# A change to a kernel

A Trainium2 kernel in raw Bass. Each change is traced through the code before it is run; then its result is given, and at the end why.

## The inputs

From the reference program:

~~~python
D_MODEL = 1024
BATCH = 1
SEQ = 512
DEPTH = 2
DEC_BATCH = 8
DEC_SEQ = 4
PAST_LEN = 2048
PAGE_SIZE = 128
HEAD_DIM = 64
EPS = 1e-6
ROPE_THETA = 10000.0
NEG_INF = -1e30
BIG = 1e9
FOX_HEADS = 8
FOX_WIDTH = FOX_HEADS * HEAD_DIM
FOX_QBLOCK = 128
FOX_GATE_BIAS = 4.0
POOL_WINDOWS = (2, 4, 8, 16)
POOL_GROUPS = len(POOL_WINDOWS)
POOL_WIDTH = D_MODEL - FOX_WIDTH
POOL_GROUP_CH = POOL_WIDTH // POOL_GROUPS
POOL_BUF = max(POOL_WINDOWS) - 1
AB_IN = 3 * FOX_WIDTH + FOX_HEADS + POOL_WIDTH
NSA_HEADS = D_MODEL // HEAD_DIM
NSA_KV_HEADS = 4
NSA_KV_WIDTH = NSA_KV_HEADS * HEAD_DIM
NSA_BRANCHES = 3
NSA_IN = NSA_HEADS * HEAD_DIM + 6 * NSA_KV_WIDTH + NSA_BRANCHES * NSA_HEADS
CMP_BLOCK = 32
CMP_STRIDE = 16
CMP_HIDDEN = 256
SEL_BLOCK = 64
SEL_TOPK = 16
WINDOW = 512
NSA_QBLOCK = 32
D_FF = ((8 * D_MODEL + 3 * 256 - 1) // (3 * 256)) * 256
N_AB = (DEPTH + 1) // 2
N_NSA = DEPTH // 2
kernel_name = 'fox_pool_nsa_adaln_decoder_step'
~~~

The reference program's inputs, by name, type and shape:

~~~text
x_prompt: float32 [1, 512, 1024]
x_sample: float32 [8, 4, 1024]
cache_fox_k: float32 [1, 160, 128, 8, 64]
cache_fox_v: float32 [1, 160, 128, 8, 64]
cache_fox_logf: float32 [1, 160, 128, 8]
state_pool: float32 [1, 8, 15, 512]
cache_nsa_kc: float32 [1, 160, 128, 4, 64]
cache_nsa_vc: float32 [1, 160, 128, 4, 64]
cache_nsa_ks: float32 [1, 160, 128, 4, 64]
cache_nsa_vs: float32 [1, 160, 128, 4, 64]
state_nsa_kw: float32 [1, 8, 512, 4, 64]
state_nsa_vw: float32 [1, 8, 512, 4, 64]
page_table: int32 [8, 16]
c_prompt: float32 [1, 1024]
c_sample: float32 [8, 1024]
w_mod: float32 [2, 1024, 6144]
b_mod: float32 [2, 6144]
norm_mix: float32 [2, 1024]
norm_ffn: float32 [2, 1024]
w_up: float32 [2, 1024, 5632]
w_down: float32 [2, 2816, 1024]
ab_w_in: float32 [1, 1024, 2056]
ab_b_fgate: float32 [1, 8]
ab_q_norm: float32 [1, 64]
ab_k_norm: float32 [1, 64]
ab_pool_map: float32 [1, 4, 128, 128]
ab_pool_scale: float32 [1, 512]
ab_w_out: float32 [1, 1024, 1024]
nsa_w_in: float32 [1, 1024, 2608]
nsa_b_gate: float32 [1, 48]
nsa_q_norm: float32 [1, 64]
nsa_k_norm: float32 [1, 3, 64]
nsa_cmp_pos_k: float32 [1, 32, 64]
nsa_cmp_w1_k: float32 [1, 2048, 256]
nsa_cmp_w2_k: float32 [1, 256, 64]
nsa_cmp_pos_v: float32 [1, 32, 64]
nsa_cmp_w1_v: float32 [1, 2048, 256]
nsa_cmp_w2_v: float32 [1, 256, 64]
nsa_w_out: float32 [1, 1024, 1024]
~~~

## The kernel

This version passes the check below. Parts that the changes do not touch are left out, as marked.

~~~python
from contextlib import ExitStack, contextmanager
import numpy as np
import concourse.bass as bass
from concourse import mybir
F32 = mybir.dt.float32
I32 = mybir.dt.int32
U32 = mybir.dt.uint32
F32R = mybir.dt.float32r
ALU = mybir.AluOpType
ACT = mybir.ActivationFunctionType
AX = mybir.AxisListType
ds = bass.ds
# ... lines 13 to 15 left out
TP = 512
NB = 8
TS = 4
# ... lines 19 to 21 left out
PT_TILES = TP // P
PAST = 2048
PAGE = 128
HD = 64
# ... lines 26 to 29 left out
FH = 8
# ... lines 31 to 45 left out
CONST = 6 * P + 2 * NT + 4 * RUN + PT_TILES * NCMP_P + 1 + NSEL + NS + 1
def meal_tile(tile):
    return tile[:, 0:512], tile[:, 512:].rearrange("p (s n) -> p s n", n=2048)
def take(engine, semaphore, value=1):
    engine.wait_ge(semaphore, value)
    engine.sem_clear(semaphore)
class Chain:
    def __init__(self, engine, semaphore):
        self.engine, self.semaphore = engine, semaphore
    def __call__(self, instruction):
        instruction.then_inc(self.semaphore, 1)
        self.engine.wait_ge(self.semaphore, 1)
        self.engine.sem_clear(self.semaphore)
class Kernel:
# ... lines 60 to 64 left out
    def stage(self):
# ... lines 66 to 68 left out
        with ExitStack() as held:
# ... lines 70 to 72 left out
            def sem(name):
                made.append(held.enter_context(nc.semaphore(f"{name}_{number}")))
                return made[-1]
# ... lines 76 to 88 left out
    def setup(self, early_sem):
        nc, i = self.nc, self.i
        self.ps = self.top.enter_context(nc.psum_tensor("ps", [P, 8, 512], F32))
        ps = self.ps
# ... lines 93 to 97 left out
        self.ident, self.bd, self.rot, self.after, self.dmask = (part(P) for _ in range(5))
# ... lines 99 to 114 left out
        self.pages = self.keep("pages", [1, NB * PAST // PAGE], I32)
        self.n_pages = i["cache_fox_k"].shape[0]
# ... lines 117 to 119 left out
        with self.stage() as (sb, sem):
# ... lines 121 to 124 left out
            silu, tr, xev, dc = sem("silu"), sem("tr"), sem("xev"), sem("dc")
            work = self.mod_work("mod", sem, *meal_tile(sb("Wmod", [P, 512 + 8 * 2048])), [(0, 0)], [(4, 6)])
            n_vec = 15
            with nc.Block() as block:
                @block.sync
                def _(sp):
                    sp.dma_start(self.pages[:, :], i["page_table"].rearrange("(o b) n -> o (b n)", o=1)).then_inc(vec_in, 16)
# ... lines 132 to 210 left out
    def mod_work(self, name, sem, MR, W, rounds, banks):
        d = dict(rounds=rounds, banks=banks, slots=W.shape[1], W=W, MR=MR)
        d["full"] = [sem(f"{name}_full{n}") for n in range(d["slots"])]
        return d | {x: sem(f"{name}_{x}") for x in ("used", "rows", "turned", "added")}
    def mod_load(self, engine, d, n):
        (l, r), k, s = d["rounds"][n // KD], n % KD, n % d["slots"]
        if n >= d["slots"]:
            engine.wait_ge(d["used"], n - d["slots"] + 1)
        engine.dma_start(d["W"][:, s, :], self.i["w_mod"][l, k * P:(k + 1) * P, r * 2048:(r + 1) * 2048]).then_inc(d["full"][s], 16)
    def mod_bite(self, pe, d, n):
        i, k, s = n // KD, n % KD, n % d["slots"]
        pe.wait_ge(d["full"][s], 16 * (n // d["slots"] + 1))
# ... lines 223 to 226 left out
    def mod_rows(self, act, d, i):
# ... lines 228 to 230 left out
        self.nc.scalar.copy(d["MR"], self.ps[:, d["banks"][i][0], :]).then_inc(d["rows"], 1)
    def mod_turn(self, pe, d, i):
        pe.wait_ge(d["rows"], i + 1)
# ... lines 234 to 244 left out
    def norm_tiles(self, sb, sem, l, which, spare):
        mod = self.mod
        S, V, R = spare + [sb(x, [P, NT])[:, :] for x in ("S", "V", "R")[len(spare):]]
# ... lines 248 to 253 left out
        nc, X, H, s = self.nc, self.X, self.H, n["sem"]
# ... lines 255 to 273 left out
        pe.wait_ge(n["sem"]["total"], 1)
        for half in range(2):
            last = self.nc.tensor.matmul(self.ps[:, half, 0:HALF], self.ones, n["S"][:, half * HALF:(half + 1) * HALF], start=True, stop=True)
        last.then_inc(n["sem"]["ms"], 1)
# ... lines 278 to 283 left out
        nc, ps, X, H, s = self.nc, self.ps, self.X, self.H, n["sem"]
        V, R, S, A, sh = n["V"], n["R"], n["S"], n["A"], n["sh"]
# ... lines 286 to 327 left out
    def linear(self, name, w, K, blocks, x=None, out=None, residual=None, norm=None, first=None, meal=None, more=None, beside=None):
        nc, ps = self.nc, self.ps
# ... lines 330 to 332 left out
        with self.stage() as (sb, sem):
# ... lines 334 to 338 left out
            full = [sem(f"w_full{s}") for s in range(raw_slots)]
# ... lines 340 to 344 left out
            dc, x_high, x_cut, slices = sem("dc"), sem("x_high"), sem("x_cut"), sem("w_slices")
# ... lines 346 to 348 left out
            with nc.Block() as block:
                @block.sync
                def _(sp):
                    def load(j, part):
                        s = part % raw_slots
                        sp.dma_start(RAW[:, s, :, :], w[part * KL * P:(part + 1) * KL * P, ds(j * 256, 256)]
                                     .rearrange("(k p) n -> p k n", p=P)).then_inc(full[s], 16)
# ... lines 356 to 380 left out
                            pe.wait_ge(n_["sem"]["x_cut"], k + 2)
# ... lines 382 to 498 left out
    def swiglu(self, l, meal=None, more=None):
        nc, ps, H = self.nc, self.ps, self.H
        up = self.i["w_up"][l].rearrange("(k p) (u n) -> p k u n", p=P, u=2)
        down = self.i["w_down"][l]
        with self.stage() as (sb_a, sem_a):
# ... lines 504 to 506 left out
            with self.stage() as (sb, sem):
# ... lines 508 to 511 left out
                full = [sem(f"up_w_full{u}") for u in range(2)]
# ... lines 513 to 517 left out
                silu_done, silu_used, dc = sem("silu_done"), sem("silu_used"), sem("dc")
                used = [sem(f"pair_used{s}") for s in range(2)]
                with nc.Block() as block:
                    @block.sync
                    def _(sp):
                        def load(c, u):
                            sp.dma_start(RAW[:, u, :, :], up[:, :, u, ds(c * P, P)]).then_inc(full[u], 16)
# ... lines 525 to 549 left out
                            pe.wait_ge(n_["sem"]["x_cut"], k + 2)
# ... lines 551 to 613 left out
        nc, ps, X = self.nc, self.ps, self.X
# ... lines 615 to 655 left out
        self.norm = norm["sem"]
        self.WF, self.WP, self.FB = sb("WF", [P, KD, FH]), sb("WP", [P, KD, 32]), sb("FB", [FH, 1])
        self.LT, self.TOT, self.SAME = sb("LT", [P, 5, FH]), sb("TOT", [P, NB]), sb("SAMEf", [P, 32])
# ... lines 659 to 675 left out
        nc, ps, k_ = self.k.nc, self.k.ps, self.k
# ... lines 677 to 699 left out
        nc, ps = self.k.nc, self.k.ps
# ... lines 701 to 710 left out
        nc, ps, k = self.k.nc, self.k.ps, self.k
# ... lines 712 to 755 left out
        self.norm = norm["sem"]
# ... lines 757 to 766 left out
        nc, ps, M = self.k.nc, self.k.ps, self.M
# ... lines 768 to 792 left out
        nc, ps, M, G = self.k.nc, self.k.ps, self.M, self.G
# ... lines 794 to 810 left out
class Mixers(Kernel):
    def head_norm(self, PT, tiles, rope, loads=None, meal=None):
        nc, ps, CT = self.nc, self.ps, self.CT
        N = len(tiles)
        J = (N + 3) // 4
# ... lines 816 to 818 left out
        with self.stage() as (sb, sem):
            SQ = sb("SQ", [P, RING, NT])
            V, R, T = sb("V", [P, NT]), sb("R", [P, NT]), sb("T", [P, NT])
            SUM, SPREAD, SAME = sb("SUM", [P, J, 32]), sb("SPREAD", [P, J, P]), sb("SAMEh", [P, 32])
            if rope:
                ROT, TA, TB = sb("ROT", [P, len(gains), P]), sb("TA", [P, 3, NT]), sb("TB", [P, 2, NT])
            made, sq, summed, v, ln, r, root, turned, b_done, rows, spread, scaled, added, dc = (sem("hn_" + n) for n in (
                "made", "sq", "summed", "v", "ln", "r", "root", "turned", "b", "rows", "spread", "scaled", "added", "dc"))
# ... lines 827 to 830 left out
            with nc.Block() as block:
# ... lines 832 to 836 left out
                def _(act):
                    for t, (c, _) in enumerate(tiles):
                        if t >= RING:
                            act.wait_ge(summed, t // RING)
# ... lines 841 to 848 left out
                def _(pe):
                    def sums(j):
# ... lines 851 to 856 left out
                        last.then_inc(summed, 1)
                    def turn(t):
                        c, g = tiles[t]
                        if t >= 2:
                            pe.wait_ge(b_done, t - 1)
                        for h in range(2):
                            last = nc.tensor.matmul(ps[:, 2 + 2 * (t % 2) + h, 0:HALF], ROT[:, gains.index(g), :], PT[:, c, h * HALF:(h + 1) * HALF],
                                                    start=True, stop=True)
                        last.then_inc(turned, 1)
                    pe.wait_ge(made, 1)
                    for j in range(J):
                        for t in range(2 * j, 2 * j + 2 if rope else 0):
                            turn(t)
                        sums(j)
                    for t in range(2 * J, N if rope else 0):
                        turn(t)
# ... lines 873 to 875 left out
                    for t in range(N):
# ... lines 877 to 884 left out
                        last.then_inc(spread, 1)
                @block.vector
                def _(dve):
                    link = Chain(dve, dc)
                    def find_roots():
                        dve.wait_ge(summed, J)
# ... lines 891 to 896 left out
                    def cosine(t):
# ... lines 898 to 900 left out
                        nc.vector.scalar_tensor_tensor(TA[:, t % 3, :], PT[:, c, :], CT[:, g:g + 1], self.cos, ALU.mult, ALU.mult).then_inc(rows, 1)
# ... lines 902 to 904 left out
                    link(nc.vector.tensor_reduce(SAME[:, :], self.ident.rearrange("p (a r) -> p r a", a=4), AX.X, ALU.add))
# ... lines 906 to 908 left out
                    link(nc.vector.tensor_copy(SPREAD[:, :, :].rearrange("p j (e d) -> p j e d", e=2),
                                               SAME[:, 0:2 * J].rearrange("p (j e) -> p j e", e=2).unsqueeze(3).to_broadcast([P, J, 2, HD])))
                    dve.sem_inc(made, 1)
                    if rope:
                        cosine(0)
                        for t, (c, _) in enumerate(tiles):
# ... lines 915 to 925 left out
                            dve.wait_ge(rows, t + 1)
# ... lines 927 to 932 left out
                    for t, (c, g) in enumerate(tiles):
                        dve.wait_ge(spread, t + 1)
# ... lines 935 to 941 left out
    def to_tokens(self, PT, first, n, TOK, ring):
        nc, ps = self.nc, self.ps
        with self.stage() as (sb, sem):
            tr, ev = sem("tok_tr"), [sem("tok_ev_act"), sem("tok_ev_dve")]
            units = [(t, q) for t in range(5) for q in range(n // 4)]
            def evacuated(engine, u):
                engine.wait_ge(ev[0], (u + 1) // 2)
                if u >= 2:
                    engine.wait_ge(ev[1], u // 2)
            def copy(engine, start):
                for u in range(start, len(units), 2):
                    t, q = units[u]
                    w = P if t < 4 else NS
                    engine.wait_ge(tr, u + 1)
# ... lines 956 to 976 left out
    def store_tokens(self, sp, TOK, stores, st):
        o, count = self.o, 0
        for name, c, width, row in stores:
            sp.dma_start(o[name + "_p"][0, 0].rearrange("(t p) h d -> p t (h d)", p=P), TOK[:, 0:4, c:c + width]).then_inc(st, 16)
            rows = o[name + "_s"][0].rearrange("b t h d -> b t (h d)")
            for b in range(NB if row else 1):
                if row:
                    sp.dma_start(rows[b, row:row + TS, :], TOK[b * TS:(b + 1) * TS, 4, c:c + width]).then_inc(st, 16)
                else:
                    sp.dma_start(rows.rearrange("b t f -> (b t) f"), TOK[0:NS, 4, c:c + width]).then_inc(st, 16)
            count += 1 + (NB if row else 1)
        sp.wait_ge(st, 16 * count)
    def pooling(self, PT, meal):
        nc, ps, i, o, H = self.nc, self.ps, self.i, self.o, self.H
        EX, NE = POOLW[-1] - 1, POOLW[-1] - 1 + TS
        with self.stage() as (sb, sem):
# ... lines 993 to 996 left out
            ld, tr, ev, mm, st, dc, dd = (sem("pl_" + n) for n in ("ld", "tr", "ev", "mm", "st", "dc", "d"))
            with nc.Block() as block:
# ... lines 999 to 1037 left out
                def _(dve):
                    link = Chain(dve, dc)
# ... lines 1040 to 1070 left out
class Attention(Mixers):
    def prompt_tiles(self, sb, sem, n_units, key_slots):
# ... lines 1073 to 1076 left out
        names = ("consts", "queries", "q_high", "keys", "scores", "maxima", "bank_read", "turned", "out_act", "out_dve", "valued", "combined",
                 "added", "dc")
        return T, {n: sem("pa_" + n) for n in names}
    def prompt_attention(self, T, sems, groups, heads, keysets, outs, setup_dve, store):
        nc, ps = self.nc, self.ps
        QS, P3, PTB, NM, RC, O, T2, ID, MASK, KT, PC = (T[n] for n in ("QS", "P3", "PTB", "NM", "RC", "O", "T", "ID", "MASK", "KT", "PC"))
        S_BANKS, T_BANK, O_BANK = 4, 4, 6
        TURN, COPY, PV, COMBINE, LAG = 2, 3, 4, 6, 9
# ... lines 1085 to 1107 left out
        for k, K in enumerate(keysets):
# ... lines 1109 to 1111 left out
            at = max(0, first_use["k", k] - 6, 0 if before is None else last_use["k", before] + 1)
            key_at.setdefault(at, []).append(k)
        keys_made = [k for at in sorted(key_at) for k in key_at[at]]
# ... lines 1115 to 1123 left out
        with nc.Block() as block:
# ... lines 1125 to 1128 left out
            def _(pe):
                pe.wait_ge(sems["consts"], 1)
                for step in range(steps):
# ... lines 1132 to 1135 left out
                    if kind == "unit":
# ... lines 1137 to 1140 left out
                        if first_use["q", G["head"]] == step:
                            pe.wait_ge(sems["queries"], G["head"] + 1)
# ... lines 1143 to 1153 left out
                        last.then_inc(sems["scores"], 1)
                    elif kind == "out":
# ... lines 1156 to 1161 left out
                        last.then_inc(sems["scores"], 1)
# ... lines 1163 to 1189 left out
            def _(act):
                for step in range(steps):
# ... lines 1192 to 1211 left out
                    elif kind == "out":
                        act.wait_ge(sems["scores"], made[step] + 1)
                        nc.scalar.copy(outs[n], ps[:, made[step] % S_BANKS, :]).then_inc(sems["bank_read"], 1)
            @block.vector
            def _(dve):
                link = Chain(dve, sems["dc"])
# ... lines 1218 to 1221 left out
                for step in range(steps):
                    for k in key_at.get(step, ()):
# ... lines 1224 to 1226 left out
                        if key_before[k] is not None:
                            dve.wait_ge(sems["scores"], made[key_before[k]] + 1)
# ... lines 1229 to 1242 left out
                    if kind == "unit":
                        dve.wait_ge(sems["scores"], made[step] + 1)
# ... lines 1245 to 1247 left out
                    if n is not None and units[n][1] == PT_TILES - 1:
                        g = units[n][0]
                        G = groups[g]
                        rows = ps[:, O_BANK + g % 2, 0:PT_TILES * (HD + 1)].rearrange("p (i x) -> p i x", x=HD + 1)
                        dve.wait_ge(sems["valued"], n + 1)
                        share = RC[:, g % 2, :]
                        link(nc.vector.reciprocal(share, rows[:, :, HD]))
                        if G["gate"] is not None:
                            link(nc.vector.tensor_tensor(share, share, G["gate"], ALU.mult))
                        if G["first"]:
                            if G["chunk"] >= 2:
                                dve.wait_ge(sems["scores"], made[out_place[G["chunk"] - 2]] + 1)
# ... lines 1260 to 1264 left out
                        nc.vector.tensor_tensor(dst, rows[:, :, 0:HD], share.unsqueeze(2).to_broadcast([P, PT_TILES, HD]),
                                                ALU.mult).then_inc(sems["combined"], 1)
            @block.gpsimd
            def _(pool):
                placed = summed = 0
                for step in range(steps):
                    for h in query_at.get(step, ()):
                        own, other, src = heads[h]["own"], heads[h]["other"], heads[h]["src"]
                        if h >= 4:
                            pool.wait_ge(sems["scores"], made[last_use["q", h - 4]] + 1)
                        if summed:
                            pool.wait_ge(sems["added"], summed)
                        if placed:
                            pool.wait_ge(sems["queries"], placed)
# ... lines 1279 to 1281 left out
                        nc.gpsimd.tensor_tensor(QS[other, h % 4, :], src, QS[own, h % 4, :].bitcast(F32), ALU.subtract).then_inc(sems["queries"], 1)
                    n = unit_of(step, COMBINE)
                    if n is not None and units[n][1] == PT_TILES - 1 and not groups[units[n][0]]["first"]:
# ... lines 1285 to 1288 left out
                        if summed:
                            pool.wait_ge(sems["added"], summed)
                        if placed:
                            pool.wait_ge(sems["queries"], placed)
                        summed = adds[g]
# ... lines 1294 to 1327 left out
    def fox_decode(self, QN, VN, NC, EP, first):
        nc, ps, i, H = self.nc, self.ps, self.i, self.H
        R = FH * TS
        PAGES = PAST // PAGE
        QUARTERS = 4
        PER = PAGES // QUARTERS
        v_pages = i["cache_fox_v"][0].rearrange("n t h d -> n t (h d)")
        S_BANK, NEW, TURN, TURN_NEW, OUT, HEADS, STATS = (0, 1), 2, 3, 4, 5, 6, 7
        with self.stage() as (sb, sem):
            KP, VP = sb("KP", [P, 2, PAGES, 512]), sb("VP", [P, 2, PAGES, 512])
            QBA = sb("QBA", [P, NB, 4 * R])
            PR, PN = sb("PR", [P, 512]), sb("PN", [R, NS])
            SN, NM, RS = sb("SN", [R, NS]), sb("NM", [P, 3]), sb("RS", [P, 2])
            PTT, PTN = sb("PTT", [P, 512]), sb("PTN", [NS, R])
            LEAST, ROW, W = sb("LEAST", [1, R]), sb("ROW", [1, P]), sb("W", [P, 3])
# ... lines 1343 to 1386 stand in the diff
                        for hp in range(4):
                            for a in range(QUARTERS):
                                last = nc.tensor.matmul(ps[a * R:(a + 1) * R, S_BANK[s], :], QBA[:, b, hp * R:(hp + 1) * R],
                                                        KP[:, s, PER * a:PER * (a + 1), hp * P:(hp + 1) * P], start=(hp == 0), stop=(hp == 3),
                                                        skip_group_check=True)
                            for n in range(PER if hp == 0 else 0):
                                for a in range(QUARTERS):
# ... lines 1394 to 1422 stand in the diff
                        act.wait_ge(maxima, b + 1)
                        if b:
                            act.wait_ge(turned, b)
                        nc.scalar.activation(PR[:, :], ps[:, S_BANK[b % 2], :], ACT.Exp, bias=NM[:, 2:3], accum_out=RS[:, 0:1])
                        nc.scalar.activation(PN[:, :], SN[:, :], ACT.Exp, bias=NM[0:R, 2:3], accum_out=RS[0:R, 1:2]).then_inc(probs, 1)
                        act.wait_ge(row_ready, b + 1)
                        nc.scalar.activation(ROW[:, :], ROW[:, :], ACT.Exp).then_inc(row_exp, 1)
                        act.wait_ge(turned, b + 1)
                        if b:
                            act.wait_ge(pv, b)
                        nc.scalar.copy(PTT[:, :], ps[:, TURN, :])
                        nc.scalar.copy(PTN[:, :], ps[0:NS, TURN_NEW, 0:R]).then_inc(turned_out, 1)
                @block.vector
                def _(dve):
                    link = Chain(dve, dc)
                    nc.vector.memset(QBA[:, :, :], 0.0)
                    nc.vector.memset(RS[:, :], 0.0)
                    link(nc.vector.tensor_reduce(SAME[:, 0:R], self.ident.rearrange("p (a r) -> p r a", a=QUARTERS), AX.X, ALU.add))
                    nc.vector.tensor_copy(SAME[:, R:].rearrange("p (a r) -> p a r", r=R), SAME[:, 0:R].unsqueeze(1).to_broadcast([P, QUARTERS - 1, R]))
                    link(nc.vector.memset(NM[:, :], NEG))
                    for hp in range(4):
                        for e in range(2):
                            rr, col = slice(e * HD, (e + 1) * HD), hp * R + (2 * hp + e) * TS
                            last = nc.vector.tensor_copy(QBA[rr, :, col:col + TS], QN[rr, hp, :].rearrange("p (b q) -> p b q", b=NB))
# ... lines 1447 to 1453 stand in the diff
                        link(nc.vector.tensor_tensor(SN[:, :], ps[0:R, NEW, 0:NS], MASK[:, b, :], ALU.add))
                        nc.vector.tensor_reduce(NM[0:R, 1:2], SN[:, :], AX.X, ALU.max)
# ... lines 1456 to 1461 stand in the diff
                        link(nc.vector.tensor_tensor(ROW[:, :].rearrange("p (a r) -> p a r", a=QUARTERS),
                                                     LEAST[:, :].unsqueeze(1).to_broadcast([1, QUARTERS, R]), quarters, ALU.subtract))
                        dve.sem_inc(row_ready, 1)
                        dve.wait_ge(spread, b + 1)
                        dve.wait_ge(probs, b + 1)
                        nc.vector.tensor_copy(W[:, 2:3], ps[:, STATS, 128:129])
# ... lines 1468 to 1484 stand in the diff
                self.mod_load(sp, late, n)
        with self.stage() as (sb0, sem0):
            first = sb0("RAWout", [P, 4, 256])[:, :, :], sem0("out_in")
            self.fox_mixer(first)
            self.linear("out", self.i["ab_w_out"][0], KD, 4, self.H, residual=(0, 16), first=first, more=loads)
    def fox_mixer(self, first):
        nc = self.nc
        with self.stage() as (sb, _):
            NC, EP = sb("NC", [FH, NT]), sb("EP", [P, NB, PAGE])
            QN, VN = sb("QN", [P, 8, NS]), sb("VN", [NS, 512])
            with self.stage() as (sb2, sem2):
                PT, stored = sb2("PT", [P, 16, NT]), sem2("tok_stored")
                self.linear("in", self.i["ab_w_in"], KD, 8, out=PT, norm=(0, 0), meal=(self.early, 0, 4, 6),
                            more=lambda sp: [self.mod_load(sp, self.early, n) for n in range(6, 12)], beside=Forget(self, PT, NC, EP))
# ... lines 1499 to 1510 left out
class Trunk(Attention):
    def nsa_loads(self, sp, W1, W2, PR, w_in, copied):
        i, o = self.i, self.o
        keep = 512 - TS
        for v, n in enumerate("kv"):
# ... lines 1516 to 1521 left out
    def prepare_compression(self, W1, W2, PB, PR, w_in, PT, TOK, QS, KN, VN, VE, meal):
        nc, ps = self.nc, self.ps
        with self.stage() as (sb, sem):
            PC, ROW = sb("PC", [P, 2, 16, 32]), sb("ROW", [P, 2 * 256])
# ... lines 1526 to 1575 left out
    def cmp_pairs(self, engine, s, c, v, PT, parity):
        for g in range(4):
            rows = slice((g % 2) * HD, (g % 2 + 1) * HD)
            src = PT[rows, 8 + 2 * v + g // 2, 0:TP].rearrange("p (c k t) -> p k c t", k=8, t=2)[:, :, :, parity]
            dst = c["CT"][parity * HD:(parity + 1) * HD, v, :, g, :]
            if parity:
# ... lines 1582 to 1618 left out
        nc, ps = self.nc, self.ps
# ... lines 1620 to 1632 left out
    CMP_SEMS = ("ea", "ed", "hid", "gx", "gs", "gu", "gt", "gh", "w2", "dc")
    def cmp_prompt(self, PT, c, KCP, VCP, meal):
        nc, ps, n = self.nc, self.ps, TP // STRIDE
        with self.stage() as (_, sem):
            s = {x: sem("cp_" + x) for x in self.CMP_SEMS}
            with nc.Block() as block:
# ... lines 1639 to 1659 left out
                def _(dve):
                    link = Chain(dve, s["dc"])
# ... lines 1662 to 1704 left out
    def key_pages(self, engine, b, dst, full):
        for n in range(PAST // PAGE):
            at = b * (PAST // PAGE) + n
            page = engine.value_load(self.pages[0:1, at:at + 1], min_val=0, max_val=self.n_pages - 1)
            engine.dma_start(dst[:, n, :], self.i["cache_nsa_ks"][ds(page, 1), :, :].rearrange("a p f -> p (a f)")).then_inc(full, 16)
    def nsa_compress(self, W2, PB, KC, VC, KS, ks_full):
        nc, ps, i = self.nc, self.ps, self.i
        PAGES, KU = PAST // PAGE, 8
        units = [(b, v) for v in range(2) for b in range(NB)]
        loads = [("w", 0)] + [("c", u) for u in range(NB)] + [("w", 1)] + [("c", u) for u in range(NB, 2 * NB)]
        SLOTS = 2
# ... lines 1716 to 1719 left out
        for r, x in enumerate(loads):
            total = totals[r % SLOTS]
            total[0] += 16 if x[0] == "w" else 16 * (PAGES // 2)
            total[1] += 0 if x[0] == "w" else 16 * (PAGES // 2)
            by_sp.append(total[0])
            by_pool.append(total[1])
        with self.stage() as (sb, sem):
# ... lines 1727 to 1730 left out
            full = [sem(f"cc_full{n}") for n in range(SLOTS)]
            pool_full = [sem(f"cc_pool_full{n}") for n in range(SLOTS)]
            high, cut, used, hidden, summed, squared, scaled, tanh, ready, projected, stored, dc = (sem("cc_" + n) for n in (
                "high", "cut", "used", "hidden", "summed", "squared", "scaled", "tanh", "ready", "projected", "stored", "dc"))
            def slot_free(engine, r):
                if r >= SLOTS:
                    engine.wait_ge(cut, order[r - SLOTS, KU - 1] + 1)
            def pages(engine, r, first, signal):
                b, v = units[loads[r][1]]
                for n in range(first, first + PAGES // 2):
                    at = b * PAGES + n
                    page = engine.value_load(self.pages[0:1, at:at + 1], min_val=0, max_val=self.n_pages - 1)
                    engine.dma_start(RAW[:, r % SLOTS, n * 256:(n + 1) * 256], i["cache_nsa_kc" if v == 0 else "cache_nsa_vc"][ds(page, 1), :, :]
                                     .rearrange("a p f -> p (a f)")).then_inc(signal[r % SLOTS], 16)
            def part(r, k):
# ... lines 1746 to 1750 left out
                return hi, lo, raw.rearrange("p (n k g c) -> p k n c g", n=PAGES, k=KU, g=4)[:, k, :, :, :]
            def slice_free(engine, u, k):
                if k < KU - 1:
                    engine.wait_ge(used, (KU - 1) * u + k + 1)
                else:
                    engine.wait_ge(hidden, 2 * u + 2)
            with nc.Block(no_gpsimd_drain=True) as block:
                @block.sync
                def _(sp):
                    for r, x in enumerate(loads):
                        slot_free(sp, r)
                        if x[0] == "w":
                            w1 = i["nsa_cmp_w1_" + "kv"[x[1]]][0]
                            sp.dma_start(RAW[:, r % SLOTS, :].rearrange("p (k n) -> p k n", k=2 * KU),
                                         w1.rearrange("(k p) n -> p k n", p=P)).then_inc(full[r % SLOTS], 16)
                        else:
                            pages(sp, r, 0, full)
# ... lines 1768 to 1770 left out
                def _(pool):
                    for r, x in enumerate(loads):
                        if x[0] == "c":
                            slot_free(pool, r)
                            pages(pool, r, PAGES // 2, pool_full)
                @block.tensor
                def _(pe):
# ... lines 1778 to 1794 left out
                    for u, (b, v) in enumerate(units):
                        if u >= 2:
                            pe.wait_ge(summed, 2 * (u - 1))
# ... lines 1798 to 1817 left out
                def _(act):
                    def high_part(r, k):
                        if k == 0:
                            act.wait_ge(full[r % SLOTS], by_sp[r])
# ... lines 1822 to 1829 left out
                    def gelu(j):
                        for m in range(2):
                            act.wait_ge(summed, 2 * j + m + 1)
# ... lines 1833 to 1842 left out
                def _(dve):
                    link = Chain(dve, dc)
# ... lines 1845 to 1851 left out
                    def gelu(j):
# ... lines 1853 to 1855 left out
                        for m in range(2):
                            dve.wait_ge(hidden, 2 * j + m + 1)
                            nc.vector.tensor_scalar(XG[:, m, :], ps[:, 2 * (j % 2) + m, :], PB[:, v, m:m + 1], None, ALU.add).then_inc(summed, 1)
# ... lines 1859 to 1873 left out
    def nsa_decode(self, QS, KN, VN, GB, KC, VC, KS, ks_full, first):
        nc, ps, i, H = self.nc, self.ps, self.i, self.H
        PAGES, WT, PAIRS = PAST // PAGE, 512 // P, NB // 2
# ... lines 1877 to 1879 left out
        WIN, CMP, NEW, OUT = 4, 5, 6, 7
        C_T, IMP, M32 = 192, 320, 384
        with self.stage() as (sb, sem):
# ... lines 1883 to 1895 left out
            const_in = sem("nd_const")
            vs_full, odd_full = [sem(f"nd_vs_full{n}") for n in range(VSLOTS)], sem("nd_odd_full")
            kw_full, vw_full = [sem(f"nd_kw_full{n}") for n in range(2)], [sem(f"nd_vw_full{n}") for n in range(2)]
            queries, cmp_done, win_done, sel_done, c_max, c_exp, c_probs, c_turned, sct_out, c_sums, imp, chosen, masked = (sem("nd_" + n) for n in (
                "queries", "cmp_done", "win_done", "sel_done", "c_max", "c_exp", "c_probs", "c_turned", "sct_out", "c_sums", "imp", "chosen",
                "masked"))
            news, block_max, w_max, w_probs, w_turned, w_out, s_max, s_probs, s_turned, s_out_act, s_out_dve, pv = (sem("nd_" + n) for n in (
                "news", "block_max", "w_max", "w_probs", "w_turned", "w_out", "s_max", "s_probs", "s_turned", "s_out_act", "s_out_dve", "pv"))
            o_ready, o_turned, heads_out, dc = (sem("nd_" + n) for n in ("o_ready", "o_turned", "heads_out", "dc"))
            with nc.Block(no_gpsimd_drain=True) as block:
                @block.sync
                def _(sp):
                    at = CONST + PAGES * FH * TS
                    for r in range(PAIRS):
# ... lines 1910 to 1913 left out
                        if r == 0:
                            sp.dma_start(MASK[:, :, :].rearrange("p b n -> p (b n)"), i["const"][:, at:at + NB * NS]).then_inc(const_in, 16)
                            sp.dma_start(WM[:, :], i["const"][:, at + NB * NS:at + NB * NS + TS]).then_inc(const_in, 16)
# ... lines 1917 to 1921 left out
                def _(pool):
# ... lines 1923 to 1930 left out
                    for r in range(1, PAIRS):
                        if r >= 2:
                            pool.wait_ge(pv, r - 1)
# ... lines 1934 to 1936 left out
                        pool.wait_ge(pv, r)
# ... lines 1938 to 1940 left out
                def _(pe):
                    def rows(g):
                        return slice(32 * g, 32 * g + 32)
                    def small_scores(r):
# ... lines 1945 to 1948 left out
                        for t in range(2):
                            for g in range(4):
                                last = nc.tensor.matmul(ps[rows(g), CMP, 0:NCMP], QB[:, r, t, g, :], KC[:, 2 * r + t, g // 2, :],
                                                        start=(t == 0), stop=(t == 1))
                        last.then_inc(cmp_done, 1)
                        for n in range(2):
                            for t in range(2):
                                for g in range(4):
                                    nc.tensor.matmul(ps[rows(g), NEW, n * NS:(n + 1) * NS], QB[:, r, t, g, :], KN[:, 2 * n + g // 2, :],
# ... lines 1958 to 1960 left out
                        for t in range(2):
                            for g in range(4):
                                last = nc.tensor.matmul(ps[rows(g), WIN, :], QB[:, r, t, g, :], KW[:, t, (g // 2) * 512:(g // 2 + 1) * 512],
                                                        start=(t == 0), stop=(t == 1))
                        last.then_inc(win_done, 1)
                    def selected_scores(r, half):
                        pe.wait_ge(ks_full[0], 16 * PAGES * (r + 1))
                        if r:
                            pe.wait_ge(odd_full, 16 * PAGES * r)
                        else:
                            pe.wait_ge(ks_full[1], 16 * PAGES)
# ... lines 1972 to 1974 left out
                        for bank in (2 * half, 2 * half + 1):
                            for t in range(2):
                                for g in range(4):
                                    last = nc.tensor.matmul(ps[rows(g), bank, :], QB[:, r, t, g, :],
# ... lines 1979 to 2005 left out
                    def value_groups(x, t, terms):
                        for n, (probs, values) in enumerate(terms):
# ... lines 2008 to 2031 left out
                    def selected_values(r):
# ... lines 2033 to 2041 left out
                        last.then_inc(pv, 1)
# ... lines 2043 to 2045 left out
                    pe.wait_ge(queries, 1)
# ... lines 2047 to 2084 left out
                def _(dve):
# ... lines 2086 to 2094 left out
                    dve.sem_inc(queries, 1)
# ... lines 2096 to 2100 left out
                    dve.wait_ge(const_in, 32)
# ... lines 2102 to 2149 left out
                    def output(r):
                        dve.wait_ge(s_probs, r + 1)
                        sums = RS[:, 2:6].rearrange("p (x a) -> p x a", a=2)
                        link(nc.vector.tensor_tensor(RS[:, 0:2], sums[:, :, 0], sums[:, :, 1], ALU.add))
                        link(nc.vector.reciprocal(RS[:, 0:2], RS[:, 0:2]))
                        gates = GR[:, :].rearrange("p (x a t) -> p x a t", x=NSA_BR, t=2)[:, :, r, :]
                        nc.vector.tensor_copy(SH[:, 0:1, :], gates[:, 0:1, :])
                        link(nc.vector.tensor_tensor(SH[:, 1:3, :], gates[:, 1:3, :], RS[:, 0:2].unsqueeze(2).to_broadcast([P, 2, 2]), ALU.mult))
                        dve.wait_ge(pv, r + 1)
                        link(nc.vector.tensor_tensor(PARTS[:, :, :], ps[:, OUT, 0:6 * HD].rearrange("p (s d) -> p s d", d=HD),
                                                     SH[:, :, :].rearrange("p x t -> p (x t)").unsqueeze(2).to_broadcast([P, 6, HD]), ALU.mult))
                        by_dim = PARTS[:, :, :].rearrange("p s d -> p d s")
                        nc.vector.tensor_reduce(O[:, 0, :], by_dim, AX.X, ALU.add)
                        nc.vector.tensor_reduce(O[:, 1, :], by_dim, AX.X, ALU.add).then_inc(o_ready, 1)
                    def heads(r):
                        dve.wait_ge(o_turned, r + 1)
                        turned = ps[:, OUT, 384:512].rearrange("p (gp e t x) -> p gp e t x", gp=2, e=2, t=2)
                        for e in range(2):
                            rr = slice(e * HD, (e + 1) * HD)
                            for t in range(2):
                                at = TP + (2 * r + t) * TS
# ... lines 2171 to 2245 left out
def constants():
# ... lines 2247 to 2272 left out
    spread = p[:, None] == (np.arange(64) // 16 * TS + np.arange(64) % TS)[None, :]
# ... lines 2274 to 2316 left out
~~~

## The check

Each version is built for the chip and then run in the instruction-level simulator with its race detector on. The run must end, and the outputs must be finite and agree with the reference within bounds. A version can fail by a data race, a semaphore race, a deadlock, NaN or inf, wrong values, a read of memory that it has not written, or a refusal by the build. The simulator fills memory that was never written with NaN and refuses most reads of bytes that still belong to an earlier tile. The race detector takes semaphore waits and drains, with what follows from them, as order. Queue order serves between TensorE's matmuls and transposes, except in the row-tile case below; on another engine it does not order a compute instruction's write after an earlier compute instruction's read, whatever the distance. It also counts as data races, when nothing orders them, two engines on one PSUM bank and 32-partition quadrant, reads included; two matmuls from different row tiles of one tiling mode into one bank and quadrant; and two Pool instructions in which different Q7 cores both read or both write the same 16 partitions, the cores being counted from each operand's start partition. A wait on an engine's compute instruction covers its earlier compute instructions. Most reads of SBUF or PSUM bytes last written under another tensor's name are refused, padding included.

## Change 1, to the kernel above

~~~diff
--- before.py
+++ after.py
@@ -1343,44 +1343,44 @@
             O = sb("O", [P, 512])
             SEL, MASK, SAME = sb("SEL", [P, PAGES, R]), sb("MASK", [R, NB, NS]), sb("SAME", [P, P])
             const_in = sem("fd_const")
-            k_full, v_full = ([sem(f"fd_{n}_full{s}") for s in range(2)] for n in "kv")
+            k_full, v_full, k_pool_full, v_pool_full = ([sem(f"fd_{n}_full{s}") for s in range(2)] for n in ("k", "v", "k_pool", "v_pool"))
             queries, scores, maxima, probs = (sem("fd_" + n) for n in ("queries", "scores", "maxima", "probs"))
             turned, turned_out, pv, o_out, o_turned, heads_out = (sem("fd_" + n) for n in (
                 "turned", "turned_out", "pv", "o_out", "o_turned", "heads_out"))
             m_turned, row_ready, row_exp, spread, weighed, summed, dc = (sem("fd_" + n) for n in (
                 "m_turned", "row_ready", "row_exp", "spread", "weighed", "summed", "dc"))
+            def sequences(engine, parity, k_full, v_full):
+                def pages(b, full, tile, rows):
+                    for n in range(parity, PAGES, 2):
+                        at = b * PAGES + n
+                        page = engine.value_load(self.pages[0:1, at:at + 1], min_val=0, max_val=self.n_pages - 1)
+                        engine.dma_start(tile[:, b % 2, n, :], rows[ds(page, 1), :, :].rearrange("a p f -> p (a f)")).then_inc(full[b % 2], 16)
+                pages(0, k_full, KP, i["cache_fox_k"])
+                for b in range(NB):
+                    if b + 1 < NB:
+                        if b >= 1:
+                            engine.wait_ge(scores, b)
+                        pages(b + 1, k_full, KP, i["cache_fox_k"])
+                    if b >= 2:
+                        engine.wait_ge(pv, b - 1)
+                    pages(b, v_full, VP, v_pages)
             with nc.Block(no_gpsimd_drain=True) as block:
                 @block.sync
                 def _(sp):
                     at = CONST + PAGES * R
                     sp.dma_start(SEL[:, :, :].rearrange("p n r -> p (n r)"), i["const"][:, CONST:at]).then_inc(const_in, 16)
                     sp.dma_start(MASK[:, :, :].rearrange("p b n -> p (b n)"), i["const"][0:R, at:at + NB * NS]).then_inc(const_in, 16)
-                    for b in range(NB):
-                        if b >= 2:
-                            sp.wait_ge(scores, b - 1)
-                        for n in range(PAGES):
-                            at = b * PAGES + n
-                            page = sp.value_load(self.pages[0:1, at:at + 1], min_val=0, max_val=self.n_pages - 1)
-                            sp.dma_start(KP[:, b % 2, n, :], i["cache_fox_k"][ds(page, 1), :, :].rearrange("a p f -> p (a f)")).then_inc(k_full[b % 2], 16)
+                    sequences(sp, 0, k_full, v_full)
                     self.start_out(sp, i["ab_w_out"][0], first)
                 @block.gpsimd
                 def _(pool):
-                    for b in range(NB):
-                        if b >= 2:
-                            pool.wait_ge(pv, b - 1)
-                        for n in range(PAGES):
-                            at = b * PAGES + n
-                            page = pool.value_load(self.pages[0:1, at:at + 1], min_val=0, max_val=self.n_pages - 1)
-                            pool.dma_start(VP[:, b % 2, n, :], v_pages[ds(page, 1), :, :].rearrange("a p f -> p (a f)")).then_inc(v_full[b % 2], 16)
+                    sequences(pool, 1, k_pool_full, v_pool_full)
                 @block.tensor
                 def _(pe):
-                    pe.wait_ge(const_in, 32)
-                    pe.wait_ge(queries, 1)
-                    for b in range(NB):
+                    def past_scores(b):
                         s = b % 2
-                        pe.wait_ge(k_full[s], 16 * PAGES * (b // 2 + 1))
-                        if b >= 2:
-                            pe.wait_ge(probs, b - 1)
+                        pe.wait_ge(k_full[s], 8 * PAGES * (b // 2 + 1))
+                        pe.wait_ge(k_pool_full[s], 8 * PAGES * (b // 2 + 1))
                         nc.tensor.matmul(ps[0:R, NEW, 0:NS], self.sel8[0:FH, :], NC[:, TP:NT], start=True, stop=False)
                         for hp in range(4):
                             nc.tensor.matmul(ps[0:R, NEW, 0:NS], QBA[:, b, hp * R:(hp + 1) * R], QN[:, 4 + hp, :], start=False, stop=(hp == 3))
@@ -1394,29 +1394,50 @@
                                     nc.tensor.matmul(ps[a * R:(a + 1) * R, S_BANK[s], n * P:(n + 1) * P], SEL[:, PER * a + n, :], EP[:, b, :],
                                                      start=False, stop=False, skip_group_check=True)
                         last.then_inc(scores, 1)
+                    def turn(b):
                         pe.wait_ge(maxima, b + 1)
                         nc.tensor.transpose(ps[0:1, STATS, 0:P], NM[:, 2:3], self.ident).then_inc(m_turned, 1)
                         pe.wait_ge(probs, b + 1)
                         for n in range(PER):
                             nc.tensor.transpose(ps[:, TURN, n * P:(n + 1) * P], PR[:, n * P:(n + 1) * P], self.ident)
                         nc.tensor.transpose(ps[0:NS, TURN_NEW, 0:R], PN[:, :], self.ident[0:R, 0:R]).then_inc(turned, 1)
+                    def spread_row(b):
                         pe.wait_ge(row_exp, b + 1)
                         nc.tensor.matmul(ps[:, STATS, 128:129], ROW[:, :], self.ones[0:1, 0:1], start=True, stop=True).then_inc(spread, 1)
+                    def values(b):
+                        s = b % 2
                         pe.wait_ge(turned_out, b + 1)
-                        pe.wait_ge(v_full[s], 16 * PAGES * (b // 2 + 1))
+                        pe.wait_ge(v_full[s], 8 * PAGES * (b // 2 + 1))
+                        pe.wait_ge(v_pool_full[s], 8 * PAGES * (b // 2 + 1))
                         for n in range(PER):
                             for a in range(QUARTERS):
                                 nc.tensor.matmul(ps[a * R:(a + 1) * R, OUT, :], PTT[:, n * P + a * R:n * P + (a + 1) * R],
                                                  VP[:, s, PER * a + n, :], start=(n == 0), stop=(n == PER - 1 and a > 0), skip_group_check=True)
+                            if n == 1:
+                                pe.wait_ge(weighed, b + 1)
+                                nc.tensor.matmul(ps[:, STATS, 129:130], SAME[:, :], W[:, 1:2], start=True, stop=True).then_inc(summed, 1)
                         nc.tensor.matmul(ps[0:R, OUT, :], PTN[:, :], VN[:, :], start=False, stop=True, skip_group_check=True).then_inc(pv, 1)
-                        pe.wait_ge(weighed, b + 1)
-                        nc.tensor.matmul(ps[:, STATS, 129:130], SAME[:, :], W[:, 1:2], start=True, stop=True).then_inc(summed, 1)
+                    def turn_heads(b):
                         pe.wait_ge(o_out, b + 1)
                         if b:
                             pe.wait_ge(heads_out, b)
                         for hp in range(4):
                             last = nc.tensor.matmul(ps[:, HEADS, hp * R:(hp + 1) * R], O[:, hp * P:(hp + 1) * P], SAME[:, 0:R], start=True, stop=True)
                         last.then_inc(o_turned, 1)
+                    pe.wait_ge(const_in, 32)
+                    pe.wait_ge(queries, 1)
+                    past_scores(0)
+                    turn(0)
+                    spread_row(0)
+                    for b in range(NB):
+                        if b + 1 < NB:
+                            past_scores(b + 1)
+                        values(b)
+                        if b + 1 < NB:
+                            turn(b + 1)
+                        turn_heads(b)
+                        if b + 1 < NB:
+                            spread_row(b + 1)
                 @block.scalar
                 def _(act):
                     for b in range(NB):
@@ -1447,7 +1468,7 @@
                     link(last)
                     dve.sem_inc(queries, 1)
                     dve.wait_ge(const_in, 32)
-                    for b in range(NB):
+                    def maximum(b):
                         dve.wait_ge(scores, b + 1)
                         if b:
                             dve.wait_ge(row_exp, b)
@@ -1456,6 +1477,7 @@
                         link(nc.vector.tensor_reduce(NM[:, 0:1], ps[:, S_BANK[b % 2], :], AX.X, ALU.max))
                         link(nc.vector.tensor_reduce(NM[:, 2:3], NM[:, 0:2], AX.X, ALU.max, negate=True))
                         dve.sem_inc(maxima, 1)
+                    def weigh(b):
                         dve.wait_ge(m_turned, b + 1)
                         quarters = ps[0:1, STATS, 0:P].rearrange("p (a r) -> p a r", a=QUARTERS)
                         link(nc.vector.tensor_reduce(LEAST[:, :], quarters.rearrange("p a r -> p r a"), AX.X, ALU.min))
@@ -1468,17 +1490,29 @@
                         link(nc.vector.tensor_tensor(W[:, 0:1], RS[:, 0:1], RS[:, 1:2], ALU.add))
                         link(nc.vector.tensor_tensor(W[:, 1:2], W[:, 0:1], W[:, 2:3], ALU.mult))
                         dve.sem_inc(weighed, 1)
+                    def output(b):
                         dve.wait_ge(summed, b + 1)
                         link(nc.vector.reciprocal(W[:, 0:1], ps[:, STATS, 129:130]))
                         link(nc.vector.tensor_tensor(W[:, 2:3], W[:, 2:3], W[:, 0:1], ALU.mult))
                         dve.wait_ge(pv, b + 1)
                         nc.vector.tensor_scalar(O[:, :], ps[:, OUT, :], W[:, 2:3], None, ALU.mult).then_inc(o_out, 1)
+                    def by_heads(b):
                         dve.wait_ge(o_turned, b + 1)
                         heads = ps[:, HEADS, 0:4 * (R + 2 * TS)].rearrange("p (c x) -> p c x", c=4)
                         for e in range(2):
                             rr = slice(e * HD, (e + 1) * HD)
                             last = nc.vector.tensor_copy(H[rr, 0:4, TP + b * TS:TP + (b + 1) * TS], heads[rr, :, e * TS:(e + 1) * TS])
                         last.then_inc(heads_out, 1)
+                    maximum(0)
+                    weigh(0)
+                    for b in range(NB):
+                        if b + 1 < NB:
+                            maximum(b + 1)
+                        output(b)
+                        if b + 1 < NB:
+                            dve.wait_ge(o_out, b + 1)
+                            weigh(b + 1)
+                        by_heads(b)
     def fox_layer(self, late):
         def loads(sp):
             for n in range(3):
~~~

### Trace

1. The diff, in order.
- Semaphores: `k_pool_full` and `v_pool_full` are added, two each.
- Loads: `sequences` splits the pages of KP and VP by parity between SP (even) and Pool (odd). New gates are `scores` ≥ b before K of b+1, and `pv` ≥ b-1 before V of b.
- PE: the loop body becomes `past_scores`, `turn`, `spread_row`, `values` and `turn_heads`, software-pipelined by one sequence. The wait on `probs` before the scores is removed. The `summed` matmul (bank 7, column 129) moves inside `values` after n == 1. Banks are 0/1, NEW 2, TURN 3, TURN_NEW 4, OUT 5, HEADS 6, STATS 7.
- DVE: the loop becomes `maximum`, `weigh`, `output` and `by_heads`, with `maximum(b + 1)` before `output(b)` and a new wait on `o_out`. It touches NM, SN, MASK, LEAST, ROW, RS, W, O, H and banks 0, 1, 2, 5, 6, 7.
- ACT is unchanged.

2. Load counts. PAGES = 2048 // 128 = 16, so for each of KP and VP each engine issues 8 DMAs per sequence, adding 8·16 = 128 to its own semaphore for that tile. PE waits for `8 * PAGES * (b // 2 + 1)`: 128 at b=0, 128 on slot 1 at b=1, 512 at b=7 (fourth use of slot 1). Pages 0, 2, …, 14 and 1, 3, …, 15 cover the tile. The counts agree.

3. Slot reuse. Can K of sequence 2 overwrite slot 0 early? At b=1 the engine does `engine.wait_ge(scores, b)`, i.e. scores ≥ 1, reached when `past_scores(0)` has finished reading slot 0. At b=6, K of 7 needs scores ≥ 6, which is `past_scores(5)`, same slot. For V, b=2 waits pv ≥ 1, `values(0)` finished; b=7 waits pv ≥ 6, `values(5)`. Each reuse also follows PE's full wait on the previous fill, so two fills never share a semaphore's count in flight. The Trainium skill's page on DMA, "Why a DMA increments its semaphore by 16 and not by 1", requires full counts, and these are full. Closed.

4. Deadlock, loads. SP order is K0, K1, V0, K2 (scores 1), V1, K3 (scores 2), V2 (pv 1). PE order is scores(0), scores(1), values(0), scores(2), values(1), scores(3), values(2). K3 needs scores(1), already ahead of values(0). V2 needs values(0). At the end, b=7 loads no K and V7 waits pv 6. No cycle.

5. Deadlock, compute. `values(0)` waits `weighed` ≥ 1. DVE `weigh(0)` precedes `maximum(1)` and needs `m_turned` 1, `spread` 1 and `probs` 1; PE runs `turn(0)` and `spread_row(0)` first, and ACT gives `row_exp` 1 after `row_ready` 1. `turn(1)` needs `maxima` 2 and `probs` 2; `maximum(1)` needs scores 2 and `row_exp` 1, and ACT needs `turned` 1. `weigh(1)` needs `spread` 2, issued after `turn_heads(0)`, which needs only `o_out` 1 from `output(0)`, before `weigh(1)`. For b=1, `turn_heads(1)` needs `heads_out` 1 from `by_heads(0)`, before DVE's `maximum(2)`. At b=7 the guarded calls fall away and `by_heads(7)` follows `output(7)`. No cycle.

6. Score banks. Is the removed `pe.wait_ge(probs, b - 1)` still needed? `past_scores(2)` overwrites bank 0, read by ACT's exponential of sequence 0. PE has already passed `pe.wait_ge(probs, b + 1)` in `turn(0)` and `turn(1)`. NEW is overwritten by `past_scores(1)` after `turn(0)` waited `maxima` ≥ 1, which follows the linked read into SN. Closed.

7. TURN, TURN_NEW and OUT. `turn(1)` rewrites bank 3 after `values(0)` waited `turned_out` ≥ 1, so ACT's copies are over. `values(1)` rewrites OUT after `turn_heads(0)` waited `o_out` ≥ 1. ACT's PTT copy of sequence 1 waits pv ≥ 1. Closed.

8. SBUF. `maximum(1)` rewrites SN and NM after `row_exp` ≥ 1, behind ACT's two exponentials, and after `m_turned` ≥ 1 in `weigh(0)`. RS is rewritten by ACT only after `maxima` ≥ 2, behind the linked sum in `weigh(0)`. W column 1 is rewritten by `weigh(1)` after `summed` ≥ 1. W column 2 is rewritten after `dve.wait_ge(o_out, b + 1)`. O is rewritten by `output(1)` after `by_heads(0)` waited `o_turned` ≥ 1. Closed.

9. The moved `summed` matmul. Does its `start=True` damage the open group in OUT? The Trainium skill's PSUM page confines a first matmul's clear to the bank it writes; this is bank 7 against bank 5. Its own predecessor on the bank, DVE's read of column 128, is covered by `pe.wait_ge(weighed, b + 1)`. Closed.

10. STATS is bank 7 for three different results. Take b=0.
PE: `values(0)` issues `ps[:, STATS, 129:130]` with `.then_inc(summed, 1)`, finishes the OUT matmuls with `pv`, then enters `turn(1)`: `pe.wait_ge(maxima, b + 1)`, i.e. maxima ≥ 2, then `nc.tensor.transpose(ps[0:1, STATS, 0:P], NM[:, 2:3], self.ident)`.
DVE: `maximum(1)` ends with `dve.sem_inc(maxima, 1)` (value 2), and only then `output(0)` does `dve.wait_ge(summed, b + 1)` and `link(nc.vector.reciprocal(W[:, 0:1], ps[:, STATS, 129:130]))`.
Is the reciprocal finished before the transpose? The only DVE signal the transpose waits for is maxima = 2, raised before the reciprocal is issued.

11. Looking for another order between the two. PE's earlier waits in this trip are `k_full`, `k_pool_full`, `turned_out` 1, `v_full`, `v_pool_full` and `weighed` 1. None follows the reciprocal. The `o_out` wait that would cover it is in `turn_heads(0)`, after `turn(1)`. In the opposite direction, the reciprocal waits only for `summed` 1, before the transpose. The earlier form had the `o_out` wait in the same trip, ahead of the next transpose; the pipelining moved it behind. The new DVE wait on `o_out` protects W alone.

12. Do the footprints meet? The transpose writes partition 0, columns 0–127 of bank 7; the reciprocal reads partitions 0–127, column 129 of bank 7. Bytes differ, but bank 7 and quadrant 0 are shared. The Trainium skill's PSUM page says that a TensorE write and a VectorE read on one bank and quadrant collide even at disjoint columns, and asks for guarding by bank and quadrant. The intervening OUT matmuls make real overlap unlikely in time, but distance is not order. The pair repeats for b = 0 to 6.

13. Remaining STATS pairs. `spread_row(1)` comes after `turn_heads(0)` and `o_out` 1, and after `row_exp` 2, which follows the linked read of the quarters. The next `summed` matmul follows `weighed` 2. HEADS: `turn_heads(1)` waits `heads_out` 1. All closed.

14. Weighing. Loads, counts, waits and SBUF reuse hold, and no cycle exists. One fault remains: the transpose of `turn(b + 1)` into STATS is unordered against the reciprocal in `output(b)` on the same bank and quadrant, first at b=0. The missing order holds on every schedule. The forecast is a data race reported on PSUM bank 7.

Verdict before the run: it fails with a data race (chance of passing: 5 in 100).

### Result

The version failed with a data race.

~~~text
PsumBankConflict: PSUM bank conflict (core 0): DVE READ(ps) and the earlier PE WRITE(ps) both use PSUM bank 7, partitions 0-31, and nothing orders them: the earlier instruction is PE instruction #1476 and engine DVE is only synchronized with PE instructions through #1466.
Prior Instruction I-7169 :  PE Matmult wait:S[fd_maxima_11]>=2 out=[dt.float32@ps_set+3584:[[4096, 1], [1, 128]]] in=[dt.float32@CN_set:[[2111, 128], [1, 128]], dt.float32@NM_11_set+2:[[3, 128], [1, 1]]] start_tensor_calc=True stop_tensor_calc=True is_transpose=True tile_size=(128, 32) tile_position=(0, 0)  update:S[fd_m_turned_11]++1
Current Instruction I-7820 : DVE Reciprocal wait:S[fd_summed_11]>=1 out=[dt.float32@W_11_set:[[3, 128], [1, 1]]] in=[dt.float32@ps_set+3713:[[4096, 128], [1, 1]]]  update:S[fd_dc_11]++1
~~~

## Trying a fix

Steps 10 to 12 found this fault. PE instruction #1476 (I-7169) is the transpose of `turn(1)`, offset 3584 = 7·512; DVE's I-7820 is the `reciprocal` at 3713, column 129. `fd_summed_11` orders DVE only through #1466, and `fd_maxima_11` at 2 precedes the read.

~~~diff
--- before.py
+++ after.py
@@ -1397,4 +1397,6 @@
                     def turn(b):
                         pe.wait_ge(maxima, b + 1)
+                        if b:
+                            pe.wait_ge(o_out, b)
                         nc.tensor.transpose(ps[0:1, STATS, 0:P], NM[:, 2:3], self.ident).then_inc(m_turned, 1)
                         pe.wait_ge(probs, b + 1)
~~~

`o_out` at b is raised by `output(b - 1)` behind its linked reciprocal, so the bank 7 read ends before the next transpose. That output needs only `summed` and `pv` at b, both issued by `values(b - 1)` ahead of `turn(b)`, and `maximum(b)`, whose scores are done; no cycle arises. Counts and space stay unchanged, and `past_scores` and the split loads stay pipelined. The remaining risk is a hidden fault in left-out lines or the loads. Chance of passing: 92 in 100.

The patched version passed the check.

The run confirms that the wait on `o_out` in `turn` removes the race and brings no deadlock; the patched version was not run on a chip. It cures the fault but adds more order than needed: the transposes now also wait for the scaling of O, giving up their overlap with it, while the rest of the pipelining stays. For this pair an increment right after the linked reciprocal, waited for before the transpose, would suffice.

## Why change 1 failed

The deciding rule is in the check and the Trainium skill's PSUM page: a TensorE write and a VectorE read in one bank and quadrant collide even at disjoint columns. Before the change, PE's wait on `o_out`, raised behind the linked reciprocal, stood ahead of the next trip's transpose. On trn2 an actual overlap raises an error and can spoil the read, so a chip is exposed too; whether these two overlap in time was not run.

The trace in hindsight. Steps 10 to 12 decided it, and the message bears them out.

Step 12 has no support for "The intervening OUT matmuls make real overlap unlikely in time": nothing printed times them. If PE has finished them and is parked on `maxima`, that increment releases the transpose just as DVE goes on to the reciprocal, its next engine instruction.

The recounts hold: 8 DMAs, 128 and 512, and b = 0 to 6. The patched version, which differs only by the wait on `o_out` in `turn`, supports the closures of steps 2 to 9 and 13 in the simulator. Where a closure could lean on that added wait, the run does not test it alone.

To carry over. When a per-sequence loop is software-pipelined, list for each shared PSUM bank every engine's access in the new order, and check that waits, direct or through other engines, order every two accesses by different engines to the same bank and quadrant, reads included, whatever the columns.
